# A change to a kernel

A Trainium2 kernel in Tile. Each change is traced through the code before it is run; then its result is given, and at the end why.

## The inputs

From the reference program:

~~~python
D_MODEL = 1024
BATCH = 1
SEQ = 512
DEPTH = 2
N_MIXERS = 2
N_A = (DEPTH + 1) // 2
N_B = DEPTH // 2
MLA_HEADS = 16
MLA_Q_RANK = 512
MLA_KV_RANK = 256
MLA_NOPE = 64
MLA_ROPE = 32
MLA_V = 64
MLA_IN = MLA_Q_RANK + MLA_KV_RANK + MLA_ROPE
DSA_HEADS = 16
DSA_KV_HEADS = 4
DSA_GROUP = DSA_HEADS // DSA_KV_HEADS
DSA_HEAD_DIM = 64
IDX_HEADS = 8
IDX_DIM = 64
TOPK_MAX = 256
DSA_IN = (DSA_HEADS * DSA_HEAD_DIM + 2 * DSA_KV_HEADS * DSA_HEAD_DIM
          + IDX_HEADS * IDX_DIM + IDX_DIM + IDX_HEADS)
MEM_LEN = 256
XA_HEADS = 4
XA_HEAD_DIM = D_MODEL // XA_HEADS
FFN_HIDDEN = -(-8 * D_MODEL // (3 * 256)) * 256
REL_BUCKETS = 32
REL_MAX_DIST = 128
Q_BLOCK = 128
ROPE_BASE = 10000.0
LN_EPS = 1e-5
RMS_EPS = 1e-6
ALPHA = (2 * DEPTH) ** 0.25
BETA = (8 * DEPTH) ** -0.25
kernel_name = "hybrid_mla_dsa_deepnorm_block"
gather_rows = jax.vmap(lambda table, idx: table[idx])
_drawn_inputs = setup_inputs
def setup_inputs(seed: int = 0) -> dict:
    key = jax.random.key(seed)
    ks = jax.random.split(key, 24)
    f32 = jnp.float32
    def w(k, shape, fan_in, scale=1.0):
        return jax.random.normal(k, shape, f32) * (fan_in ** -0.5) * scale
    x = jax.random.normal(ks[0], (BATCH, SEQ, D_MODEL), f32)
    mem = jax.random.normal(ks[1], (BATCH, MEM_LEN, D_MODEL), f32)
    offset = jax.random.randint(ks[2], (BATCH, 1), 0, 1024, dtype=jnp.int32)
    positions = (offset + jnp.arange(SEQ, dtype=jnp.int32)[None, :]).astype(jnp.int32)
    rel_bias = jax.random.normal(ks[3], (REL_BUCKETS, DSA_HEADS), f32) * 0.5
    return {
        "x": x,
        "mem": mem,
        "positions": positions,
        "rel_bias": rel_bias,
        "mla_w_in": w(ks[4], (N_A, D_MODEL, MLA_IN), D_MODEL),
        "mla_q_norm": 1.0 + 0.01 * jax.random.normal(ks[5], (N_A, MLA_Q_RANK), f32),
        "mla_w_uq": w(ks[6], (N_A, MLA_Q_RANK, MLA_HEADS * (MLA_NOPE + MLA_ROPE)), MLA_Q_RANK),
        "mla_kv_norm": 1.0 + 0.01 * jax.random.normal(ks[7], (N_A, MLA_KV_RANK), f32),
        "mla_w_ukv": w(ks[8], (N_A, MLA_KV_RANK, MLA_HEADS * (MLA_NOPE + MLA_V)), MLA_KV_RANK),
        "mla_w_o": w(ks[9], (N_A, MLA_HEADS * MLA_V, D_MODEL), MLA_HEADS * MLA_V, BETA),
        "dsa_w_in": w(ks[10], (N_B, D_MODEL, DSA_IN), D_MODEL),
        "dsa_w_o": w(ks[11], (N_B, DSA_HEADS * DSA_HEAD_DIM, D_MODEL), DSA_HEADS * DSA_HEAD_DIM, BETA),
        "xa_w_q": w(ks[12], (DEPTH, D_MODEL, D_MODEL), D_MODEL),
        "xa_w_kv": w(ks[13], (DEPTH, D_MODEL, 2 * D_MODEL), D_MODEL),
        "xa_w_o": w(ks[14], (DEPTH, D_MODEL, D_MODEL), D_MODEL, BETA),
        "ffn_w_in": w(ks[15], (DEPTH, D_MODEL, 2 * FFN_HIDDEN), D_MODEL),
        "ffn_w_down": w(ks[16], (DEPTH, FFN_HIDDEN, D_MODEL), FFN_HIDDEN, BETA),
        "ln_g": 1.0 + 0.01 * jax.random.normal(ks[17], (DEPTH, 3, D_MODEL), f32),
        "ln_b": 0.01 * jax.random.normal(ks[18], (DEPTH, 3, D_MODEL), f32),
    }
def setup_inputs(seed=0):
    import zlib
    import numpy as np
    out = dict(_drawn_inputs(seed))
    spreads = {}
    factors = {'mla_q_norm': 8.0, 'mla_kv_norm': 8.0}
    for name, (base, spread) in spreads.items():
        noise = np.random.default_rng([zlib.crc32(name.encode()), seed]).standard_normal(out[name].shape)
        drawn = base * np.exp(spread * noise) if base else spread * noise
        out[name] = __import__('jax').numpy.asarray(drawn.astype(out[name].dtype))
    for name, factor in factors.items():
        out[name] = (out[name] * factor).astype(out[name].dtype)
    return out
~~~

## The kernel

This version passes the check below. Parts that the changes do not touch are left out, as marked.

~~~python
import math
from contextlib import ExitStack
import numpy as np
import concourse.bass as bass
import concourse.tile as tile
from concourse import mybir
from concourse.masks import make_identity
from concourse._compat import with_exitstack
F32 = mybir.dt.float32
FR = mybir.dt.float32r
I32 = mybir.dt.int32
AF = mybir.ActivationFunctionType
ALU = mybir.AluOpType
AX = mybir.AxisListType
PSUM = bass.MemoryType.PSUM
DRAM = bass.MemoryType.DRAM
P = 128
S = 512
D = 1024
NT = S // P
NK = D // P
MEM = 256
FFN = 2816
NJ = FFN // P
FFN_GROUPS = ((0, 2), (2, 6), (6, 10), (10, 14), (14, 18), (18, 22))
NG = len(FFN_GROUPS) - 2
F0 = FFN_GROUPS[0][1] * P
FS = FFN_GROUPS[-1][0] * P
ALPHA = 4.0 ** 0.25
LN_EPS = 1e-5
RMS_EPS = 1e-6
BIG = 2.0 ** 100
TOPK = 128
GW = 640
WARM = 8
NV = 256 + 8 + 64
NC0 = 256 + 32 + 16
INV_FREQ = [1.0, 0.5623413324356079, 0.3162277638912201, 0.17782793939113617,
            0.10000000149011612, 0.05623413249850273, 0.03162277489900589, 0.017782794311642647,
            0.009999999776482582, 0.005623413249850273, 0.003162277629598975, 0.0017782794311642647,
            0.0010000000474974513, 0.000562341301701963, 0.0003162277571391314, 0.00017782794020604342]
BUCKET_LO = [0, 1, 2, 3, 4, 5, 6, 7, 8, 9, 10, 11, 12, 13, 14, 15, 16, 19, 21, 24, 27, 31, 35, 40,
             46, 52, 59, 67, 77, 87, 99, 113]
def _constants():
    c = np.zeros((P, 8), np.float32)
    r = np.arange(P)
    c[:, 0] = np.array(INV_FREQ, np.float32)[r % 16]
    sw = (r >= 64) & (r % 32 < 16)
    c[sw, 0] *= -1.0
    c[:64, 1] = 0.25
    c[:64, 2] = np.pi / 2
    lo = np.array(BUCKET_LO, np.float32)
    hi = np.concatenate([lo[1:], [np.float32(3e38)]])
    lo[0] = -3e38
    c[:, 3] = lo[r % 32]
    c[:, 4] = hi[r % 32]
    d = 511.0 - np.arange(GW)
    oh = ((d[None] >= lo[:, None]) & (d[None] < hi[:, None])).astype(np.float32)
    return c, oh
@with_exitstack
def tile_hybrid_mla_dsa_deepnorm_block(ctx: ExitStack, tc: tile.TileContext, A: dict, out: bass.AP):
    nc = tc.nc
    cp = ctx.enter_context(tc.tile_pool(name="cp", bufs=1))
    wp = ctx.enter_context(tc.tile_pool(name="wp", bufs=5))
    tp = ctx.enter_context(tc.tile_pool(name="tp", bufs=2))
    pp = ctx.enter_context(tc.tile_pool(name="pp", bufs=4, space=PSUM))
    dp = ctx.enter_context(tc.tile_pool(name="dp", bufs=1, space=DRAM))
    uid = [0]
    def nm(s):
        uid[0] += 1
        return f"{s}_{uid[0]}"
    def t2(dt=F32, shape=(P, 512)):
        return tp.tile(list(shape), dt, tag="t2", name=nm("t2"), bufs=39)
    def t8(dt=FR, shape=(P, 4, 512)):
        return tp.tile(list(shape), dt, tag="t8", name=nm("t8"), bufs=9)
    def small(n=1):
        return tp.tile([P, n], F32, tag="sm", name=nm("sm"), bufs=32)
    def bank(tag, shape=(P, 512)):
        return pp.tile(list(shape), F32, tag=tag, name=nm("ps"))
    def behind(ins):
        return tc.issue_after(ins.ins) if ins else ExitStack()
    low = [None]
    def split(h, l, src, eng=None, after=None):
        nc.scalar.copy(h, src)
        with behind(after):
            low[0] = (eng or nc.vector).tensor_tensor(l, src, h.bitcast(F32), op=ALU.subtract)
    def split_pe(h, l, ps):
        first = nc.scalar.copy(h, ps)
        nc.tensor.matmul(ps, identn, h, start=False, stop=True, skip_group_check=True)
        nc.scalar.copy(l, ps)
        return first
    def chunk(src, shape, eng=None, after=(None, None)):
        n = int(np.prod(shape[1:]))
        raw = wp.tile([P, 1024], F32, tag="raw", name=nm("raw"), bufs=3)
        with behind(after[0]):
            nc.sync.dma_start(raw[:, :n], src)
        h = wp.tile([P, 1024], FR, tag="wh", name=nm("wh"))
        l = wp.tile([P, 1024], FR, tag="wl", name=nm("wl"))
        split(h[:, :n], l[:, :n], raw[:, :n], eng, after[1])
        if len(shape) == 2:
            return h[:, :n], l[:, :n]
        k = shape[1]
        return (h[:, :n].rearrange("p (k m) -> p k m", k=k), l[:, :n].rearrange("p (k m) -> p k m", k=k))
    def mm3(ps, st, mv, start, stop, more=False):
        nc.tensor.matmul(ps, st[0], mv[0], start=start, stop=False, skip_group_check=more)
        nc.tensor.matmul(ps, st[0], mv[1], start=False, stop=False, skip_group_check=more)
        return nc.tensor.matmul(ps, st[1], mv[0], start=False, stop=stop, skip_group_check=more)
    ident = cp.tile([P, P], F32, name="ident")
    make_identity(nc, ident)
    warm = pp.tile([P, 512], F32, tag="b", name="warm")
    for _ in range(WARM):
        nc.tensor.matmul(warm[:, 0:P], ident, ident, start=True, stop=True)
    identr = cp.tile([P, P], FR, name="identr")
    nc.vector.tensor_copy(identr, ident)
    identn = cp.tile([P, P], FR, name="identn")
    nc.vector.tensor_scalar(identn, ident, -1.0, None, op0=ALU.mult)
    mask = t2()
    nc.gpsimd.memset(mask, 0.0)
    nc.gpsimd.affine_select(out=mask[:, 384:512], in_=mask[:, 384:512], pattern=[[-1, 128]],
                            compare_op=ALU.is_ge, fill=-BIG, base=0, channel_multiplier=1)
    cst = cp.tile([P, 8], F32, name="cst")
    mhalf = cp.tile([P, 1], F32, name="mhalf")
    nc.gpsimd.memset(mhalf, -0.5)
    X = [None, None]
    def x_of(tt):
        return X[tt // 2][:, tt % 2]
    def load_x(src):
        for i in range(2):
            X[i] = t8(F32, (P, 2, D))
            nc.sync.dma_start(X[i], src[2 * P * i:2 * P * i + 2 * P, :].rearrange("(t p) d -> p t d", p=P))
    xsp = dp.tile([S, D], F32, name="xsp")
    scr = dp.tile([5, 16, P, GW], F32, name="scr")
    vscr = dp.tile([16, GW], F32, name="vscr")
    flag = cp.tile([1, 1], I32, name="flag")
    ones = cp.tile([P, 1], F32, name="ones")
    nc.gpsimd.memset(ones, 1.0)
    def hi_lo(src, rows, cols):
        res = []
        for op, arg in ((ALU.arith_shift_right, 16), (ALU.bitwise_and, 0xFFFF)):
            i_ = t2(I32)
            f_ = t2()
            nc.vector.tensor_scalar(i_[:rows, :cols], src, arg, None, op0=op)
            nc.vector.tensor_copy(f_[:rows, :cols], i_[:rows, :cols])
            res.append(f_)
        return res
    raw_x = [t8(F32) for _ in range(2)]
    def threes(tag, dt, bufs=5):
        ts = [wp.tile([P, 1024], dt, tag=tag, name=nm(tag), bufs=bufs) for _ in range(3)]
        return [t[:, 0:3 * NC0].rearrange("p (k m) -> p k m", k=3) for t in ts]
    raw_w = threes("raw", F32, 3)
    xr = A["xT"].rearrange("c p (k t) -> c p k t", k=2)
    wr = A["w_ckv"].rearrange("p (k m) -> p k m", k=NK)
    for i, ks in enumerate((slice(0, 1), slice(1, 3))):
        nc.sync.dma_start(raw_x[0][:, i], xr[0, :, i])
        nc.scalar.dma_start(raw_w[0][:, ks], wr[:, ks])
    nc.sync.dma_start(raw_x[0][:, 2:4], xr[1])
    nc.scalar.dma_start(raw_w[1], wr[:, 3:6])
    nc.sync.dma_start(raw_x[1][:, 0:2], xr[2])
    nc.scalar.dma_start(raw_w[2][:, 0:2], wr[:, 6:8])
    nc.sync.dma_start(raw_x[1][:, 2:4], xr[3])
    posi = t2(I32)
    nc.sync.dma_start(posi, A["positions"].broadcast_to((P, S)))
    nc.sync.dma_start(cst, A["consts"])
    NR, NC = 73, 7
    def general_bias():
        yield
        pn = t2(I32)
        for i in range(2):
            nc.sync.dma_start(pn[:NR, NC * i:NC * i + NC], A["positions"][0, i:i + NR * NC].rearrange("(p c) -> p c", c=NC))
        fh, fl = hi_lo(pn[:NR, :2 * NC], NR, 2 * NC)
        dd = t2()
        for f_, o in ((fh, 0), (fl, NC)):
            nc.vector.tensor_tensor(dd[:NR, o:o + NC], f_[:NR, NC:2 * NC], f_[:NR, 0:NC], op=ALU.subtract)
        nc.vector.scalar_tensor_tensor(dd[:NR, 0:NC], dd[:NR, 0:NC], 65536.0, dd[:NR, NC:2 * NC], op0=ALU.mult, op1=ALU.add)
        nc.vector.tensor_scalar(dd[:NR, 0:NC], dd[:NR, 0:NC], 1.0, None, op0=ALU.not_equal)
# ... lines 176 to 185 left out
        r = nc.values_load(flag[0:1, 0:1], engines=(mybir.EngineType.Pool,), min_val=0, max_val=1)
        with tc.If(r != 0):
            pk_, pq_ = t2(I32), t2(I32)
            g.dma_start(pk_, A["positions"].broadcast_to((P, S)))
# ... lines 190 to 203 left out
            for qt in range(NT):
                c0 = 127 + 384 - 128 * qt
                for kb in range(qt + 1):
# ... lines 207 to 212 left out
                    for b in range(32):
                        now, nxt = ge[b % 2], ge[(b + 1) % 2]
                        if b < 31:
                            g.tensor_scalar(nxt, d, float(BUCKET_LO[b + 1]), None, op0=ALU.is_ge)
                            g.tensor_tensor(now, now, nxt, op=ALU.subtract)
                        for c in range(4):
                            dst = acc[c] if b == 0 else tmp
# ... lines 220 to 230 left out
    def bias_table():
        relb = t2()
        nc.sync.dma_start(relb[0:32, 0:16], A["rel_bias"])
        oh = t2()
        nc.sync.dma_start(oh[0:32], A["onehot"][:, 0:S])
        yield
        pb = bank("a")
        nc.tensor.matmul(pb[0:16], relb[0:32, 0:16], oh[0:32], start=True, stop=True)
        vb, vn = t2(), t2(F32, (P, GW - S))
        nc.scalar.mul(vb[0:16], pb[0:16], 8.0)
        nc.sync.dma_start(vscr[:, 0:S], vb[0:16])
        nc.gpsimd.memset(vn[0:16], -BIG)
        nc.sync.dma_start(vscr[:, S:GW], vn[0:16])
        yield
    def bias_rows(h):
        dst = scr[0, h]
        nc.sync.dma_start(bass.AP(tensor=dst.tensor, offset=dst.offset, ap=[[GW + 1, P], [1, GW - 1]]),
                          vscr[h:h + 1, 0:GW - 1].broadcast_to((P, GW - 1)))
    def rstd_of(var, scale, eps):
        a = small()
        nc.vector.tensor_scalar(a, var, scale, eps, op0=ALU.mult, op1=ALU.add)
        b = small()
        nc.gpsimd.tensor_tensor(b, a, mhalf, op=ALU.pow)
        return b
    def k_of(tiles, k):
        h, l = tiles[k // 4]
        return h[:, k % 4], l[:, k % 4]
    def load_ln(i, j):
        gb = t8(F32, (P, 2, D))
        nc.sync.dma_start(gb[:, 0], A["ln_g"][i, j:j + 1].broadcast_to((P, D)))
        nc.sync.dma_start(gb[:, 1], A["ln_b"][i, j:j + 1].broadcast_to((P, D)))
        return gb
    LASTS = (((0, 512), (512, 1024)), ((0, 768), (768, 1024)))
    TAIL = ((0, 256), (256, 512))
    class Norm:
        def __init__(self, gb, last=False, spill=False):
            self.gb, self.last, self.spill = gb, last, spill
            self.stats = {}
            self.XT = None if last else [(t8(), t8()) for _ in range(2)]
        def stat(self, tt, n, c0=0, c1=512):
            if tt not in self.stats:
                self.stats[tt] = small(24)
                self.ns = {**getattr(self, "ns", {}), tt: 0}
            i = self.ns[tt]
            self.ns[tt] += 1
            nc.vector.bn_stats(self.stats[tt][:, 6 * i:6 * i + 6], x_of(tt)[:, 512 * n + c0:512 * n + c1])
        def finish(self, tt):
            self.affine(tt)
            self.turn(tt)
        def affine(self, tt):
            mv = small(2)
            nc.vector.bn_aggr(mv, self.stats[tt][:, 0:6 * self.ns[tt]].rearrange("p (a b) -> p a b", b=6))
            rs = rstd_of(mv[:, 1:2], 1.0, LN_EPS)
            if self.last:
                for (c0, c1), eng in zip(LASTS[tt == NT - 1], (nc.vector, nc.gpsimd)):
                    sl = slice(c0, c1)
                    nc.vector.scalar_tensor_tensor(x_of(tt)[:, sl], x_of(tt)[:, sl], mv[:, 0:1], self.gb[:, 0, sl],
                                                   op0=ALU.subtract, op1=ALU.mult)
                for (c0, c1), eng in zip(LASTS[tt == NT - 1], (nc.vector, nc.gpsimd)):
                    sl = slice(c0, c1)
                    if eng is nc.vector:
                        eng.scalar_tensor_tensor(x_of(tt)[:, sl], x_of(tt)[:, sl], rs, self.gb[:, 1, sl],
                                                 op0=ALU.mult, op1=ALU.add)
                    else:
                        nc.scalar.mul(x_of(tt)[:, sl], x_of(tt)[:, sl], rs)
                        eng.tensor_tensor(x_of(tt)[:, sl], x_of(tt)[:, sl], self.gb[:, 1, sl], op=ALU.add)
                    nc.sync.dma_start(out[P * tt:P * tt + P, sl], x_of(tt)[:, sl])
                return
            for n in range(2):
                sl = slice(512 * n, 512 * n + 512)
                nc.vector.scalar_tensor_tensor(x_of(tt)[:, sl], x_of(tt)[:, sl], mv[:, 0:1], self.gb[:, 0, sl],
                                               op0=ALU.subtract, op1=ALU.mult)
                nc.vector.scalar_tensor_tensor(x_of(tt)[:, sl], x_of(tt)[:, sl], rs, self.gb[:, 1, sl],
                                               op0=ALU.mult, op1=ALU.add)
        def turn(self, tt, after=None):
            if self.last:
                return
            self.turned = after
            for n in range(2):
                pt = bank("b", (P, 4, P))
                with behind(after):
                    for k in range(4):
                        nc.tensor.transpose(pt[:, k], x_of(tt)[:, 512 * n + P * k:512 * n + P * k + P], ident)
                h, l = self.XT[n]
                split(h[:, :, P * tt:P * tt + P], l[:, :, P * tt:P * tt + P], pt)
            if self.spill:
                nc.sync.dma_start(xsp[P * tt:P * tt + P, :], x_of(tt))
    def residual(ps, tt, n, first, c0=0, c1=512):
        x = x_of(tt)[:, 512 * n + c0:512 * n + c1]
        ps = ps[:, c0:c1]
        if first:
            nc.vector.scalar_tensor_tensor(x, x, ALPHA, ps, op0=ALU.mult, op1=ALU.add)
        else:
            nc.vector.tensor_tensor(x, x, ps, op=ALU.add)
    def out_proj(src, w, kc, norm, first, pins=()):
        nk = 2 * kc
        def weights(n, c):
            pin = pins[kc * n + c] if pins else (None, None)
            return chunk(w(n, c), (P, 2, 512), nc.gpsimd if pin[1] else None, pin)
        for n in range(2):
            ws = [weights(n, c) for c in range(kc)] if n else None
            if n == 0:
                ps = [bank("b") for _ in range(NT)]
                for c in range(kc):
                    wh, wl = weights(n, c)
                    for i in range(2):
                        k = 2 * c + i
                        sh, sl = src(k)
                        for tt in range(NT):
                            ts_ = slice(P * tt, P * tt + P)
                            mm3(ps[tt], (sh[:, ts_], sl[:, ts_]), (wh[:, i], wl[:, i]), k == 0, k == nk - 1)
                for tt in range(NT):
                    residual(ps[tt], tt, n, first)
                    if norm:
                        norm.stat(tt, n)
            else:
                for tt in range(NT):
                    ts_ = slice(P * tt, P * tt + P)
                    parts = TAIL if norm.last and tt == NT - 1 else ((0, 512),)
                    for c0, c1 in parts:
                        p1 = bank("b")
                        for k in range(nk):
                            sh, sl = src(k)
                            wh, wl = ws[k // 2]
                            mm3(p1[:, c0:c1], (sh[:, ts_], sl[:, ts_]), (wh[:, k % 2, c0:c1], wl[:, k % 2, c0:c1]), k == 0, k == nk - 1)
                        early = len(parts) > 1
                        if tt and c0 == 0 and not early:
                            norm.finish(tt - 1)
                        residual(p1, tt, n, first, c0, c1)
                        norm.stat(tt, n, c0, c1)
                        if c0 == 0 and early:
                            norm.finish(tt - 1)
                norm.finish(NT - 1)
    def out_proj_tm(src, w, kc, norm):
        ws = [[chunk(w(n, c), (P, 2, 512)) for c in range(kc)] for n in range(2)]
        for tt in range(NT):
            ts_ = slice(P * tt, P * tt + P)
            def part(ps, n, k, c0, c1):
                sh, sl = src(k)
                wh, wl = ws[n][k // 2]
                return mm3(ps[:, c0:c1], (sh[:, ts_], sl[:, ts_]), (wh[:, k % 2, c0:c1], wl[:, k % 2, c0:c1]),
                           k == 0, k == 2 * kc - 1)
            first = [bank("b") for _ in range(2)] if tt == 0 else None
            if first:
                for k in range(2 * kc):
                    for n in range(2):
                        part(first[n], n, k, 0, 512)
            for n in range(2):
                parts = TAIL if n and norm.last and tt == NT - 1 else ((0, 512),)
                for c0, c1 in parts:
                    ps = first[n] if first else bank("b")
                    for k in range(0 if first else 2 * kc):
                        end = part(ps, n, k, c0, c1)
                        if tt > 1 and n == 0 and k == 1:
                            norm.turn(tt - 2, end)
                    if tt and n == 0:
                        norm.affine(tt - 1)
                    residual(ps, tt, n, False, c0, c1)
                    norm.stat(tt, n, c0, c1)
        norm.affine(NT - 1)
    HALVES = ((0, 256), (256, 512))
    def proj(ps, w, XT, cols):
        for k in range(NK):
            xh, xl = k_of(XT, k)
            end = mm3(ps[:, cols[0]:cols[1]], (w[0][:, k], w[1][:, k]),
                      (xh[:, cols[0]:cols[1]], xl[:, cols[0]:cols[1]]), k == 0, k == NK - 1)
        return end
    def proj_tiles(ws, XT, halves, norm=None):
        pss = [bank("a") for _ in ws]
        if halves:
            for cols in HALVES:
                for i, (ps, w) in enumerate(zip(pss, ws)):
                    end = proj(ps, w, XT, cols)
                    if norm and cols[0] == 0 and i in (0, 2):
                        norm.turn(2 + i // 2, end)
        else:
            for ps, w in zip(pss, ws):
                proj(ps, w, XT, (0, 512))
        return pss
    class Softmax:
        def __init__(self, parts):
            self.parts = parts
            self.nb, self.sm = small(4), small(4)
        def exp(self, i, src, scale, in1=None, after=None):
            Sx, nb = self.parts[i], self.nb[:, i:i + 1]
            if in1 is not None:
                nc.vector.tensor_tensor_reduce(out=Sx, in0=src, in1=in1, op0=ALU.add, op1=ALU.min,
                                               scale=-scale, scalar=3e38, accum_out=nb)
                src, scale = Sx, -1.0
            else:
                nc.vector.tensor_reduce(nb, src, axis=AX.X, op=ALU.max)
                nc.vector.tensor_scalar(nb, nb, -scale, None, op0=ALU.mult)
            with behind(after):
                nc.scalar.activation(Sx, src, AF.Exp, bias=nb, scale=scale, accum_out=self.sm[:, i:i + 1])
        def bcast(self, dst):
            rc = small(4)
            nc.vector.reciprocal(rc, self.sm)
            self.spread = nc.gpsimd.tensor_copy(dst, rc.unsqueeze(2).broadcast_to((P, 4, 64)))
            return self.parts
        def normalise(self):
            rc = small(4)
            nc.vector.reciprocal(rc, self.sm)
            for i, Sx in enumerate(self.parts):
                nc.vector.tensor_scalar(Sx, Sx, rc[:, i:i + 1], None, op0=ALU.mult)
            return self.parts
    def ts_of(tt):
        return slice(P * tt, P * tt + P)
    XT = [(t8(), t8()) for _ in range(2)]
# ... lines 439 to 441 left out
    def trig():
# ... lines 443 to 454 left out
        MAGIC = 1.5 * 2.0 ** 23
        for sh in (20, 10, 0):
            s = 2.0 ** sh
            if sh:
                with behind(low[0] if sh < 20 else None):
                    nc.vector.tensor_scalar(kk, ang, 1.0 / (two_pi * s), MAGIC, op0=ALU.mult, op1=ALU.add)
            else:
                nc.vector.tensor_scalar(kk, ang, 1.0 / two_pi, cst[:, 1:2], op0=ALU.mult, op1=ALU.add)
                nc.vector.tensor_scalar(kk, kk, MAGIC, None, op0=ALU.add)
            nc.vector.tensor_scalar(kk, kk, MAGIC, None, op0=ALU.subtract)
            for q in pieces:
                nc.vector.scalar_tensor_tensor(ang, kk, -q * s, ang, op0=ALU.mult, op1=ALU.add)
# ... lines 467 to 481 left out
    for c in range(4):
# ... lines 483 to 491 left out
        for i in range(2):
            k = 2 * c + i
            xh, xl = k_of(XT, k)
            for tt in range(NT):
                ts_ = ts_of(tt)
                mm3(ps2[tt][:, 0:NC0], (xh[:, ts_], xl[:, ts_]), (whs[k // 3][:, k % 3], wls[k // 3][:, k % 3]),
                    k == 0, k == NK - 1)
    steps = trig()
    next(steps)
    krs = []
    for tt in range(NT):
# ... lines 503 to 507 left out
    gq, gkv = t2(), t2()
    nc.sync.dma_start(gq, A["q_norm"].broadcast_to((P, 512)))
    nc.sync.dma_start(gkv[:, 0:256], A["kv_norm"].broadcast_to((P, 256)))
    pk = t2()
    wcq = [chunk(A["w_cq"][c], (P, 2, 512)) for c in range(4)]
    next(steps)
    def rope_key():
        pkb = bank("a")
        for tt in range(NT):
            nc.tensor.transpose(pkb[:, ts_of(tt)], krs[tt].rearrange("p a b c -> p (a b c)"), ident)
        nc.scalar.copy(pk, pkb)
    def rms_t(ps, n, tt, g, dst):
        jk = t2()
        ss = small()
        nc.scalar.activation(jk[:, :n], ps[:, :n], AF.Square, accum_out=ss)
        rs = rstd_of(ss, 1.0 / n, RMS_EPS)
        cn = t2()
        nc.vector.scalar_tensor_tensor(cn[:, :n], ps[:, :n], rs, g, op0=ALU.mult, op1=ALU.mult)
        pt = bank("b", (P, 4, P))
        for k in range(n // P):
            nc.tensor.transpose(pt[:, k], cn[:, P * k:P * k + P], ident)
        ts_ = slice(P * tt, P * tt + P)
        split(dst[0][:, :, ts_], dst[1][:, :, ts_], pt[:, 0:n // P])
    MSC = 96.0 ** -0.5
    wts = {}
    V = {}
    OF = {}
# ... lines 535 to 549 left out
    for tt in range(NT):
# ... lines 551 to 559 left out
        if tt:
            rms_t(ps2[tt], 256, tt, gkv[:, 0:256], ckv)
            rms_t(psq[tt - 1], 512, tt - 1, gq, cq)
            if tt < 3:
                next(steps)
        if tt == 2:
            ka = t2()
# ... lines 567 to 574 left out
    for i, k8 in enumerate(K8):
        if i == 0:
            nc.scalar.copy(k8[0:64, 2], ka[0:64])
            nc.scalar.copy(k8[64:128, 0], ka[0:64])
            nc.vector.tensor_tensor(k8[0:64, 3], ka[0:64], k8[0:64, 2].bitcast(F32), op=ALU.subtract)
            nc.vector.tensor_tensor(k8[64:128, 1], ka[0:64], k8[0:64, 2].bitcast(F32), op=ALU.subtract)
        else:
            nc.gpsimd.tensor_copy(k8[0:64, 2:4], K8[0][0:64, 2:4].bitcast(F32))
# ... lines 583 to 607 left out
    def mla_scores(h, q):
# ... lines 609 to 612 left out
        for qt in range(NT):
            n = P * (qt + 1)
            N = max(n, 256)
# ... lines 616 to 620 left out
    def mla_t(h, sx):
# ... lines 622 to 624 left out
        of, rb = OF[pr]
        Ss = sx.bcast(rb[:, :, e])
        PT = []
# ... lines 628 to 640 left out
    def mla_pv(h, PT):
        pr, e = h // 2, h % 2
        of, rb = OF[pr]
        po = bank("a")
        for kb in range(NT):
            Ph, Pl = PT[kb]
            m0 = min(P * kb, 256)
            vst = V[h // 4][:, kb, h % 4]
            nc.tensor.matmul(po[:, m0:], vst, Ph[:, m0:], start=(kb == 0), stop=False)
            nc.tensor.matmul(po[:, m0:], vst, Pl[:, m0:], start=False, stop=(kb == NT - 1))
        tmp = t2()
        nc.scalar.copy(tmp[0:64], po[64:128])
# ... lines 653 to 664 left out
    table = bias_table()
    next(table)
    OT8 = (t8(), t8())
    qs = {0: mla_proj(0), 1: mla_proj(1)}
    Ss = {0: mla_scores(0, qs[0])}
    qs[2] = mla_proj(2)
    for h in range(16):
        PT = mla_t(h, Ss.pop(h))
# ... lines 673 to 679 left out
        if h == 0:
            next(table)
        else:
            bias_rows(h - 1)
    bias_rows(15)
    load_x(A["x"])
    def load_mem():
        m = []
        for c in range(2):
            raw = wp.tile([P, 4, 256], F32, tag="raw", name=nm("raw"), bufs=3)
            nc.sync.dma_start(raw, A["memT"][c])
            for i in range(2):
                h, l = t2(FR, (P, 2, 256)), t2(FR, (P, 2, 256))
                split(h, l, raw[:, 2 * i:2 * i + 2])
                m += [(h[:, 0], l[:, 0]), (h[:, 1], l[:, 1])]
        return m
# ... lines 696 to 718 left out
    def cross(i, XT, m, kv0):
        OT = []
        kvs = {0: kv0}
        pairs = []
        steps = iter(())
        def more(n):
            for _ in range(n):
                next(steps, None)
        def q_proj(hd):
            ws = [chunk(A["xa_q"][i, 2 * hd + dt], (P, NK, P)) for dt in range(2)]
            pq = proj_tiles(ws, XT, hd == 0)
            Q = []
            for dt in range(2):
                q = (t2(FR), t2(FR))
                split(q[0], q[1], pq[dt])
                Q.append(q)
            return Q
        def scores(hd, Q):
            Kt = kvs[hd][0]
            Sp = [t2(), t2()]
            sx = Softmax([Sp[qt // 2][:, 256 * (qt % 2):256 * (qt % 2) + 256] for qt in range(NT)])
            for qt in range(NT):
                ps = bank("b" if hd < 2 else "a")
                ts_ = slice(P * qt, P * qt + P)
                for dt in range(2):
                    mm3(ps[:, 0:256], (Q[dt][0][:, ts_], Q[dt][1][:, ts_]), (Kt[0][:, dt], Kt[1][:, dt]), dt == 0, dt == 1)
                sx.exp(qt, ps[:, 0:256], 1.0 / 16.0)
            return sx
        def turned(sx):
            Ss = sx.normalise()
            PT = []
            for mb in range(2):
                pt = bank("a")
                for qt in range(NT):
                    nc.tensor.transpose(pt[:, P * qt:P * qt + P], Ss[qt][:, P * mb:P * mb + P], ident)
                p_ = (t2(FR), t2(FR))
                split(p_[0], p_[1], pt)
                PT.append(p_)
            return PT
# ... lines 758 to 774 left out
                pairs.append(sp_operands(*eo))
        Q = q_proj(0)
        for hd in range(4):
            if hd == 1:
                W = sp_weights(A["xa_og"][i])
            Ss = scores(hd, Q)
            if hd < 3:
                more(1)
                Q = q_proj(hd + 1)
                more(2)
            else:
                more(3)
            PT = turned(Ss)
            if hd < 3:
                more(1)
                kvs[hd + 1] = xa_kv(i, hd + 1, m)
                more(1)
            else:
                more(3)
            pv(hd, PT)
            if hd == 1:
                steps = sp_steps(pairs, W, set())
                more(1)
            elif hd == 2:
                more(1)
        for _ in steps:
            pass
        return OT
    def sp_operands(e, o):
        lo, hi = slice(0, 256), slice(256, 512)
        s12, s34 = t2(), t2()
        g = nc.gpsimd
        a11, oh, ol = t2(FR), t2(FR), t2(FR)
        split(a11[:, lo], a11[:, hi], e[:, lo])
        split(oh, ol, o)
        g.tensor_tensor(s12[:, lo], e[:, hi], o[:, hi], op=ALU.add)
        g.tensor_tensor(s12[:, hi], s12[:, lo], e[:, lo], op=ALU.subtract)
        g.tensor_tensor(s34[:, lo], e[:, lo], e[:, hi], op=ALU.subtract)
        g.tensor_tensor(s34[:, hi], o[:, lo], s12[:, hi], op=ALU.subtract)
        s12h, s12l, s34h, s34l = t2(FR), t2(FR), t2(FR), t2(FR)
        split(s12h, s12l, s12)
        split(s34h, s34l, s34)
        return {"A11": (a11[:, lo], a11[:, hi]), "A12": (oh[:, lo], ol[:, lo]), "A22": (oh[:, hi], ol[:, hi]),
                "S1": (s12h[:, lo], s12l[:, lo]), "S2": (s12h[:, hi], s12l[:, hi]),
                "S3": (s34h[:, lo], s34l[:, lo]), "S4": (s34h[:, hi], s34l[:, hi])}
    def sp_weights(src, after=None):
        if src.shape[1] == 4:
            r1, r3 = t8(F32), t8(F32)
            nc.sync.dma_start(r1, src)
            B11, B12, B22, B21, T2, T3 = [r1[:, i] for i in range(4)] + [r3[:, i] for i in range(2)]
        else:
            r1, r2, r3 = t8(F32), t8(F32), t8(F32)
            nc.sync.dma_start(r1, src[:, 0:4])
            nc.sync.dma_start(r2, src[:, 4:8])
            B11, B12, B22, B21, T2, T3 = [r[:, 2 * i:2 * i + 2].rearrange("p a b -> p (a b)")
                                          for r in (r1, r2, r3) for i in range(2)]
        g = nc.gpsimd
        with behind(after):
            g.tensor_tensor(T3, B22, B12, op=ALU.subtract)
        g.tensor_tensor(B12, B12, B11, op=ALU.subtract)
        g.tensor_tensor(T2, B22, B12, op=ALU.subtract)
        return {"B11": B11, "T1": B12, "B22": B22, "B21": B21, "T2": T2, "T3": T3}
    def sp_steps(pairs, W, touched):
        c1, c2 = [bank("b"), bank("b")], [bank("b"), bank("b")]
        def radd(ps, tt, n):
            x = x_of(tt)[:, 512 * n:512 * n + 512]
            if (tt, n) in touched:
                nc.vector.tensor_tensor(x, x, ps, op=ALU.add)
            else:
                nc.vector.scalar_tensor_tensor(x, x, ALPHA, ps, op0=ALU.mult, op1=ALU.add)
                touched.add((tt, n))
        prods = (("A11", "B11", c1, True, (0, 0)), ("A12", "B21", c2, True, (0, 0)),
                 ("S2", "T2", c1, False, (0, 1)), ("S1", "T1", c2, True, (2, 1)),
                 ("S4", "B22", c2, False, (0, 1)), ("S3", "T3", c1, False, (2, 1)),
                 ("A22", "T4", c1, False, (2, 0)))
        for op, wn, ps, start, (t0, n) in prods:
            h = wp.tile([P, 1024], FR, tag="wh", name=nm("wh"))
            l = wp.tile([P, 1024], FR, tag="wl", name=nm("wl"))
            m = 512 * len(pairs)
            split(h[:, :m], l[:, :m], W[wn])
            if wn == "B21":
                nc.gpsimd.tensor_tensor(W["B21"], W["B21"], W["T2"], op=ALU.subtract)
                W["T4"] = W["B21"]
            yield
            for t in range(2):
                ts_ = slice(P * t, P * t + P)
                for i, pr in enumerate(pairs):
                    cs = slice(512 * i, 512 * i + 512)
                    mm3(ps[t], (pr[op][0][:, ts_], pr[op][1][:, ts_]), (h[:, cs], l[:, cs]),
                        start and i == 0, i == len(pairs) - 1, not start)
                radd(ps[t], t0 + t, n)
            yield
    def ffn(i, prev, norm_of, between=None):
        XT = prev.XT
        touched = set()
        steps = iter(())
        def gate(pg, pu):
            sg = t2()
            nc.scalar.activation(sg, pg, AF.Silu)
            nc.vector.tensor_tensor(sg, pu, sg, op=ALU.mult)
            if last:
                hh = (t2(FR), t2(FR))
                split(hh[0], hh[1], sg)
                H.append(hh)
            return sg
        H = []
        for gi, (j0, j1) in enumerate(FFN_GROUPS):
            last = gi == len(FFN_GROUPS) - 1
            if between:
                next(between, None)
            pairs = []
            if gi and not last:
                W = sp_weights(A["ffn_dg"][i, gi - 1])
            for j in range(j0, j1, 2):
                if j == 0:
                    ws = [chunk(A["ffn_in"][i, jj, gu], (P, NK, P), nc.gpsimd if jj + gu == 1 else None)
                          for jj in (j, j + 1) for gu in range(2)]
                    pss = proj_tiles(ws, XT, True, prev)
                    W = sp_weights(A["ffn_d0"][i], prev.turned)
                    eo = [gate(pss[2 * jj], pss[2 * jj + 1]) for jj in range(2)]
                else:
                    eo = []
                    for jj in (j, j + 1):
                        pgu = []
                        for gu in range(2):
                            w = chunk(A["ffn_in"][i, jj, gu], (P, NK, P))
                            next(steps, None)
                            ps = bank("a")
                            proj(ps, w, XT, (0, 512))
                            next(steps, None)
                            pgu.append(ps)
                        eo.append(gate(*pgu))
                if not last:
                    pairs.append(sp_operands(*eo))
            if not last:
                steps = sp_steps(pairs, W, touched)
        norm = norm_of()
        out_proj_tm(lambda k: H[k], lambda n, c: A["ffn_dl"][i, n, c], len(H) // 2, norm)
        return norm
    norm = Norm(load_ln(0, 0))
    out_proj(lambda k: OTs[k], lambda n, c: A["mla_o"][n, c], 4, norm, True)
    mem = load_mem()
    kv0 = xa_kv(0, 0, mem)
    OT = cross(0, norm.XT, mem, kv0)
    norm = Norm(load_ln(0, 1))
    out_proj_tm(lambda k: OT[k], lambda n, c: A["xa_o"][0, n, c], 2, norm)
    norm = ffn(0, norm, lambda: Norm(load_ln(0, 2), spill=True), general_bias())
    r = nc.values_load(flag[0:1, 0:1], engines=(mybir.EngineType.SP,), min_val=0, max_val=1)
    XT = norm.XT
    def stack_q(ps, QA, QB):
        nc.scalar.copy(QA[0:64], ps[0:64])
        nc.scalar.copy(QB[64:128], ps[64:128])
        nc.vector.tensor_tensor(QA[64:128], ps[0:64], QA[0:64].bitcast(F32), op=ALU.subtract)
        nc.vector.tensor_tensor(QB[0:64], ps[64:128], QB[64:128].bitcast(F32), op=ALU.subtract)
    def stack_q_pool(ps, QA, QB):
        f = t2()
        nc.scalar.copy(f, ps)
        nc.scalar.copy(QA[0:64], ps[0:64])
        nc.scalar.copy(QB[64:128], ps[64:128])
        nc.gpsimd.tensor_tensor(QA[64:128], f[0:64], QA[0:64].bitcast(F32), op=ALU.subtract)
        nc.gpsimd.tensor_tensor(QB[0:64], f[64:128], QB[64:128].bitcast(F32), op=ALU.subtract)
    wvs = [chunk(A["w_vi"][:, NV * k0:NV * k1], (P, k1 - k0, NV), nc.gpsimd if k0 == 3 else None)
           for k0, k1 in ((0, 3), (3, 6), (6, 8))]
    VD = t8(FR, (P, 4, 4, P))
    pk = bank("b")
    wi = cp.tile([P, NT, 8], F32, name="wi")
    for tt in range(NT):
        pv = bank("a")
        ts_ = slice(P * tt, P * tt + P)
        for k in range(NK):
            xh, xl = k_of(XT, k)
            w = wvs[k // 3]
            end = mm3(pv[:, 0:NV], (xh[:, ts_], xl[:, ts_]), (w[0][:, k % 3], w[1][:, k % 3]), k == 0, k == NK - 1)
            if (tt, k) in ((0, NK - 1), (2, NK // 2 - 1)):
                norm.turn(2 + tt // 2, end)
        pv4 = pv[:, 0:256].rearrange("p (g d) -> p g d", g=4)
        split(VD[:, tt, :, 0:64], VD[:, tt, :, 64:128], pv4)
        nc.vector.tensor_scalar(wi[:, tt], pv[:, 256:264], 8.0 ** -0.5, None, op0=ALU.mult)
        ki = t2(F32, (P, 2, 64))
        nc.scalar.copy(ki, pv[:, 264:NV].unsqueeze(1).broadcast_to((P, 2, 64)))
        nc.tensor.transpose(pk[:, ts_], ki.rearrange("p a b -> p (a b)"), ident)
    KIA, KIB = t2(FR), t2(FR)
    split(KIA, KIB, pk)
    masks = [None] + [t2() for _ in range(1, NT)]
    for j in range(4):
# ... lines 960 to 963 left out
        for qt in range(1, NT):
# ... lines 965 to 967 left out
            for e in range(2):
                h = 2 * j + e
                ps = bank("b")
                nc.tensor.matmul(ps[:, :n], qi[e][:, ts_], KIA[:, :n], start=True, stop=False)
                nc.tensor.matmul(ps[:, :n], qi[e][:, ts_], KIB[:, :n], start=False, stop=True)
                rl = t2()
                nc.scalar.activation(rl[:, :n], ps[:, :n], AF.Relu, scale=0.125)
# ... lines 975 to 982 left out
    MK = t8()
    def topk(qt, its):
        n = P * (qt + 1)
        acc = masks[qt]
        for it in its:
            m8 = tp.tile([P, 8], F32, tag="m8", name=nm("m8"), bufs=4)
            nc.vector.max(out=m8, in_=acc[:, :n])
            nc.vector.match_replace(out=acc[:, :n], in_to_replace=m8, in_values=acc[:, :n], imm_value=-3e38)
        if its[-1] < TOPK // 8 - 1:
            return
        mk = MK[:, qt]
        nc.vector.tensor_scalar(mk[:, :n], acc[:, :n], -2e38, -BIG, op0=ALU.is_gt, op1=ALU.mult)
        masks[qt] = mk
    todo = [(qt, [i]) for qt in range(1, NT) for i in range(TOPK // 8)]
    NTK, NTI = 5, 1
    KA, KB = [], []
    for j in range(2):
        for _ in range(2):
            topk(*todo.pop(0))
        (pk,) = proj_tiles([chunk(A["w_k"][j], (P, NK, P), nc.gpsimd)], XT, False)
        kt_ = t8()
        for e in range(2):
# ... lines 1005 to 1008 left out
            ref = ka[64 * e:64 * e + 64].bitcast(F32)
            nc.vector.tensor_tensor(kb[64 * e:64 * e + 64], src, ref, op=ALU.subtract)
            nc.scalar.copy(kb[64 - 64 * e:128 - 64 * e], kb[64 * e:64 * e + 64].bitcast(F32))
            KA.append(ka)
            KB.append(kb)
    def dsa_bias(qt, g):
# ... lines 1015 to 1021 left out
        for i, bt in enumerate(bts):
            read = nc.sync.dma_start(bt[:, :, 0:n],
                                     scr[bass.ds(r * (1 + qt), 1), 4 * g + m * i:4 * g + m * i + m, :,
                                         c0:c0 + n].rearrange("a h p k -> p (a h) k"))
# ... lines 1026 to 1030 left out
    def dsa_scores(qt, g):
        n = P * (qt + 1)
        N = max(n, 256)
# ... lines 1034 to 1036 left out
        for i in range(4):
            ps = bank("b")
            if qt:
                nc.tensor.matmul(ps[:, :N], identr, masks[qt][:, :N], start=True, stop=False)
            nc.tensor.matmul(ps[:, :N], Q[4 * g + i][:, ts_], KA[g][:, :N], start=qt == 0, stop=False)
            nc.tensor.matmul(ps[:, :N], Q[4 * g + i][:, ts_], KB[g][:, :N], start=False, stop=True)
            sx.exp(i, ps[:, :n], 0.125, bt[i], copies[-1] if copies else None)
        return sx
    def dsa_t(qt, g, sx):
# ... lines 1046 to 1048 left out
        PT = []
# ... lines 1050 to 1061 left out
    def dsa_pv(qt, g, rb, PT):
# ... lines 1063 to 1071 left out
        for kb in range(qt + 1):
            nc.tensor.matmul(po, VD[:, kb, g], PT[kb][0], start=(kb == 0), stop=False)
            nc.tensor.matmul(po, VD[:, kb, g], PT[kb][1], start=False, stop=(kb == qt))
        tmp = t2()
        nc.scalar.copy(tmp[0:64], po[64:128])
        OF = t2(F32, (P, 2, P))
# ... lines 1078 to 1085 left out
        for i in range(2):
            oh_, ol_ = OTd[2 * g + i]
            if qt < 3:
                nc.gpsimd.tensor_copy(oh_[:, ts_], OF[:, i])
                nc.gpsimd.tensor_tensor(ol_[:, ts_], OF[:, i], oh_[:, ts_].bitcast(F32), op=ALU.subtract)
            else:
                split(oh_[:, ts_], ol_[:, ts_], OF[:, i])
    items = [(qt, g) for qt in range(NT) for g in range(4)]
    LA = 12
    Ss, PT = {}, {}
    def run_s(i):
        if i < 16:
            Ss[i] = dsa_scores(*items[i])
    def run_t(i):
        PT[i] = dsa_t(*items[i], Ss.pop(i))
    steps = {3: "s0", 4: "t0 s1", 5: "p0 t1", 6: "s2 p1", 7: "t2"}
    def run(word):
        kind, i = word[0], int(word[1:])
        if kind == "p":
            dsa_pv(*items[i], *PT.pop(i))
        else:
            (run_s if kind == "s" else run_t)(i)
    for j in range(8):
        if j < 5:
            first_bias.append(dsa_bias(j // 4, j % 4))
        for _ in range(min(NTK, len(todo))):
            topk(*todo.pop(0))
        (pq,) = proj_tiles([chunk(A["w_q"][j], (P, NK, P), nc.gpsimd)], XT, False)
        if j < 2:
            qa, qb = q8[:, 2 * j], q8[:, 2 * j + 1]
# ... lines 1116 to 1118 left out
        Q += [qa, qb]
        for word in steps.get(j, "").split():
            run(word)
    run_s(4)
# ... lines 1123 to 1142 left out
    OT = cross(1, norm.XT, mem, kv0)
    norm = Norm(load_ln(1, 1))
    out_proj_tm(lambda k: OT[k], lambda n, c: A["xa_o"][1, n, c], 2, norm)
    ffn(1, norm, lambda: Norm(load_ln(1, 2), last=True))
def _fm(w):
    k, m = w.shape
    return w.reshape(k // P, P, m // P, P).transpose(2, 1, 0, 3).reshape(m // P, P, k)
def _tm(w, kk, n):
    k, m = w.shape
    return w.reshape(k // (P * kk), kk, P, m // n, n).transpose(3, 0, 2, 1, 4).reshape(m // n, k // (P * kk), P, kk * n)
def _quarters(w, pairs):
    w = w.reshape(-1, pairs, 2, P, 2, 512)
    q = [w[:, :, a, :, b].transpose(0, 2, 1, 3) for a, b in ((0, 0), (0, 1), (1, 1), (1, 0))]
    return np.concatenate(q, 2)
def layout(inputs):
    I = {k: np.asarray(v) for k, v in inputs.items()}
# ... lines 1159 to 1194 left out
    f["ffn_in"] = np.stack([np.stack([_fm(I["ffn_w_in"][i][:, :FFN]), _fm(I["ffn_w_in"][i][:, FFN:])], 1) for i in range(2)])
    f["ffn_dg"] = np.stack([_quarters(I["ffn_w_down"][i][F0:FS], 2) for i in range(2)])
    f["ffn_d0"] = np.stack([_quarters(I["ffn_w_down"][i][:F0], 1)[0] for i in range(2)])
    f["ffn_dl"] = np.stack([_tm(I["ffn_w_down"][i][FS:], 2, 512) for i in range(2)])
    f["ln_g"] = I["ln_g"]
# ... lines 1200 to 1202 left out
def kernel(**inputs):
    import concourse.bacc as _bacc
    from concourse.bass_utils import run_bass_kernel_spmd as _run
    f = layout(inputs)
    nc = _bacc.Bacc("TRN2", target_bir_lowering=False, num_devices=1)
    arrays = {f"in_{k}_dram": v for k, v in f.items()}
    A = {k: nc.dram_tensor(f"in_{k}_dram", v.shape, mybir.dt.from_np(v.dtype), kind="ExternalInput").ap()
         for k, v in f.items()}
    out = nc.dram_tensor("out_0_dram", (S, D), F32, kind="ExternalOutput").ap()
    with tile.TileContext(nc) as tc:
        tile_hybrid_mla_dsa_deepnorm_block(tc, A, out)
    r = _run(nc, [arrays], core_ids=[0])
    return r.results[0]["out_0_dram"].reshape(1, S, D)
~~~

## The check

Each version is built for the chip and then run in the instruction-level simulator with its race detector on. The run must end, and the outputs must be finite and agree with the reference within bounds. A version can fail by a data race, a semaphore race, a deadlock, NaN or inf, wrong values, a read of memory that it has not written, or a refusal by the build. The simulator fills memory that was never written with NaN and refuses most reads of bytes that still belong to an earlier tile. Tile gives a tile its slot at its first write; tiles of one tag take their slots in the order in which the code first writes them, while other ready work may be reordered; a deadlock over slots is found when the kernel is built. The race detector takes semaphore waits and drains, with what follows from them, as order. Queue order serves between TensorE's matmuls and transposes, except in the row-tile case below; on another engine it does not order a compute instruction's write after an earlier compute instruction's read, whatever the distance. It also counts as data races, when nothing orders them, two engines on one PSUM bank and 32-partition quadrant, reads included; two matmuls from different row tiles of one tiling mode into one bank and quadrant; and two Pool instructions in which different Q7 cores both read or both write the same 16 partitions, the cores being counted from each operand's start partition. A wait on an engine's compute instruction covers its earlier compute instructions. Most reads of SBUF or PSUM bytes last written under another tensor's name are refused, padding included.

## Change 1, to the kernel above

~~~diff
--- before.py
+++ after.py
@@ -79,7 +79,7 @@
         return pp.tile(list(shape), F32, tag=tag, name=nm("ps"))
     def behind(ins):
         return tc.issue_after(ins.ins) if ins else ExitStack()
-    low = [None]
+    low, load = [None], [None]
     def split(h, l, src, eng=None, after=None):
         nc.scalar.copy(h, src)
         with behind(after):
@@ -93,7 +93,7 @@
         n = int(np.prod(shape[1:]))
         raw = wp.tile([P, 1024], F32, tag="raw", name=nm("raw"), bufs=3)
         with behind(after[0]):
-            nc.sync.dma_start(raw[:, :n], src)
+            load[0] = nc.sync.dma_start(raw[:, :n], src)
         h = wp.tile([P, 1024], FR, tag="wh", name=nm("wh"))
         l = wp.tile([P, 1024], FR, tag="wl", name=nm("wl"))
         split(h[:, :n], l[:, :n], raw[:, :n], eng, after[1])
@@ -305,7 +305,6 @@
         def turn(self, tt, after=None):
             if self.last:
                 return
-            self.turned = after
             for n in range(2):
                 pt = bank("b", (P, 4, P))
                 with behind(after):
@@ -820,7 +819,8 @@
     def sp_weights(src, after=None):
         if src.shape[1] == 4:
             r1, r3 = t8(F32), t8(F32)
-            nc.sync.dma_start(r1, src)
+            with behind(after):
+                nc.sync.dma_start(r1, src)
             B11, B12, B22, B21, T2, T3 = [r1[:, i] for i in range(4)] + [r3[:, i] for i in range(2)]
         else:
             r1, r2, r3 = t8(F32), t8(F32), t8(F32)
@@ -829,8 +829,7 @@
             B11, B12, B22, B21, T2, T3 = [r[:, 2 * i:2 * i + 2].rearrange("p a b -> p (a b)")
                                           for r in (r1, r2, r3) for i in range(2)]
         g = nc.gpsimd
-        with behind(after):
-            g.tensor_tensor(T3, B22, B12, op=ALU.subtract)
+        g.tensor_tensor(T3, B22, B12, op=ALU.subtract)
         g.tensor_tensor(B12, B12, B11, op=ALU.subtract)
         g.tensor_tensor(T2, B22, B12, op=ALU.subtract)
         return {"B11": B11, "T1": B12, "B22": B22, "B21": B21, "T2": T2, "T3": T3}
@@ -883,14 +882,16 @@
             if between:
                 next(between, None)
             pairs = []
-            if gi and not last:
-                W = sp_weights(A["ffn_dg"][i, gi - 1])
+            first = gi == 1
+            if gi == 0:
+                W = {}
+            elif not last:
+                WN = sp_weights(A["ffn_dg"][i, gi - 1])
             for j in range(j0, j1, 2):
                 if j == 0:
                     ws = [chunk(A["ffn_in"][i, jj, gu], (P, NK, P), nc.gpsimd if jj + gu == 1 else None)
                           for jj in (j, j + 1) for gu in range(2)]
                     pss = proj_tiles(ws, XT, True, prev)
-                    W = sp_weights(A["ffn_d0"][i], prev.turned)
                     eo = [gate(pss[2 * jj], pss[2 * jj + 1]) for jj in range(2)]
                 else:
                     eo = []
@@ -898,15 +899,22 @@
                         pgu = []
                         for gu in range(2):
                             w = chunk(A["ffn_in"][i, jj, gu], (P, NK, P))
-                            next(steps, None)
+                            if first and gu:
+                                W.update(sp_weights(A["ffn_d0"][i], load[0]))
+                                first = False
+                            if not first:
+                                next(steps, None)
                             ps = bank("a")
                             proj(ps, w, XT, (0, 512))
-                            next(steps, None)
+                            if not first:
+                                next(steps, None)
                             pgu.append(ps)
                         eo.append(gate(*pgu))
                 if not last:
                     pairs.append(sp_operands(*eo))
             if not last:
+                if gi:
+                    W = WN
                 steps = sp_steps(pairs, W, touched)
         norm = norm_of()
         out_proj_tm(lambda k: H[k], lambda n, c: A["ffn_dl"][i, n, c], len(H) // 2, norm)
~~~

### Trace

1. The hunks in order.
 - `low, load = [None], [None]`: a new one-element list, `load`.
 - `chunk`: `load[0]` keeps the SP DMA into the newest `raw` tile.
 - `turn`: `self.turned` is removed.
 - `sp_weights`, 4-wide branch: the DMA into `r1` (tag `t8`) now sits in `behind(after)`.
 - `sp_weights`, tail: the Pool subtraction into `T3` loses `behind(after)`.
 - `ffn` head: `W = {}` at gi = 0; groups 1 to 4 put their weights in `WN`.
 - `ffn`, j == 0: the `ffn_d0` load is removed.
 - `ffn`, inner loop: `W.update(sp_weights(A["ffn_d0"][i], load[0]))` at the first gu = 1 of group 1, and `next(steps)` is skipped before that.
 - `ffn` group end: `if gi: W = WN`.

2. Names. Is `load[0]` set when it is read? `w = chunk(...)` with gu = 1 is the line directly before the update, so `load[0]` is that chunk's SP DMA. `behind(ins)` takes `ins.ins` and adds an edge on that instruction's engine. The `r1` DMA is also issued from `nc.sync`, so the edge runs from earlier to later on one queue and cannot be circular by itself. `prev.turned` had a single printed reader, which is removed too.

3. Does the group 0 generator see an empty dict? `sp_steps(pairs, W, touched)` at the end of gi = 0 is a generator, so nothing in it runs until `next`. It holds the same object that `W.update` fills. `W = WN` at the end of gi = 1 only rebinds the name. At the first `next`, `W["B11"]` exists. The keys returned (B11, T1, B22, B21, T2, T3) cover `prods`, and `T4` is set in the B21 step. No KeyError.

4. Step count. Group 1 is (2, 6): four values of jj times two gu give 8 chunks, hence 16 `next` calls. The first chunk (jj = 2, gu = 0) skips both, leaving 14. `prods` has 7 entries with two yields each, 14 in all, and the last `radd` comes before the 14th yield. Group 0's products are therefore complete, though exactly so. Groups 2 to 4 have 16 calls for 14 yields.

5. Operands of the moved work. `B22`, `B12` and `T3` are F32 SBUF slices of `r1` and `r3`. Pool reads SBUF only, which is legal. The true dependency of the `T3` subtraction on the `r1` DMA is tracked by Tile, so dropping `behind` loses no data dependency. There is no race here.

6. Slots of tag `t8`: `bufs=9`. Which tiles are live when ffn(0) reaches group 1? `X[0]` and `X[1]` come from `load_x`, and every `radd` and every later residual updates them: 2. `prev.XT` is `[(t8(), t8()) for _ in range(2)]`: 4, read by `proj(ps, w, XT, (0, 512))` up to the last group, gi = 5. That makes 6 tiles that cannot be released during group 1, whatever the state of `gb` and the hidden lines.

7. First writes in group 1 after the change. `WN = sp_weights(A["ffn_dg"][0, 0])` comes first. `_quarters(..., 2)` concatenates four quarters of 2 rows on axis 2, so the slice has shape (128, 8, 512) and the else branch runs. The DMA into `r1` is tile 7, the DMA into `r2` is tile 8, and the Pool write of `T3` in `r3` is tile 9. All nine slots are taken. Two chunks later the update writes `ffn_d0`, of shape (128, 4, 512): the DMA into its `r1` is tile 10, and the Pool write into its `r3` is tile 11.

8. Can any of the nine be freed before tile 10 is needed?
 - The three `WN` tiles are last read by the `split(h[:, :m], l[:, :m], W[wn])` calls of group 1's generator, which is created at the end of gi = 1 and advanced in gi = 2.
 - Those splits write new `wh`/`wl` tiles. Their first writes follow, in code order within those tags, the `wh`/`wl` tiles of group 0's products, and those need `W["B11"]` from tile 10.
 - `XT` is needed for projections through gi = 5. Their `chunk` tiles also use `wh`/`wl` and queue behind group 0's product tiles.
 - `X` is written by group 0's own `radd`, so it is not free.
 Every releaser therefore waits, through tag order, on tile 10, and tile 10 waits on a release.

9. Could the scheduler place `ffn_d0` first, since other ready work may be reordered? Tiles of one tag are first written in code order, and the code writes `WN`'s r1, r2 and r3 before `ffn_d0`'s r1. Reordering cannot swap them.

10. Does the same total of 11 not also occur in the earlier code? There `ffn_d0` was written in gi = 0: 6 + 2 = 8, then dg's `r1` was the ninth. Dg's `r2` waited for `ffn_d0`'s tiles, which group 0's products in gi = 1 release without needing dg. The wait there ends. Here the set needed later holds the slots of the set needed first, so the wait has no end.

11. Remaining places. PSUM tags `a` and `b` keep their tiles and order: `c1`, `c2` take four `b` banks at the first `next`, one chunk later than before, after the turn banks of `prev`. SBUF sizes do not change, as no tag or `bufs` is altered. The hidden part of `general_bias` cannot lower the count of six.

12. Weighing. The naming, the lazy dict, the 14 steps and the Pool operands all close. The slot cycle on `t8` in the first ffn call is certain on any schedule that keeps the tag order, and it would be met while the kernel is built, before any value is computed. The forecast is a deadlock over slots.

Verdict before the run: it deadlocks (chance of passing: 3 in 100).

### Result

The version deadlocked.

~~~text
DeadlockException: Deadlock detected!
Tile t8_1063_4749 (needed by I-4751, InstDMACopy from kernel.py::823) is waiting for a slot of tag 't8' of pool 'tp' (bufs=9); all of that tag's slots are held by t8_1053_4704, t8_1054_4705, t8_1055_4706, t8_658_2508, t8_659_2510, t8_971_4191, t8_972_4192, t8_973_4193, t8_974_4194.
Tile raw_1101_4953 (needed by I-4954, InstDMACopy from kernel.py::96) is waiting for a slot of tag 'raw' of pool 'wp' (bufs=3); all of that tag's slots are held by raw_1073_4799, raw_1079_4843, raw_1095_4910.
If the tiles on a line above must be live at the same time, raise bufs= for their tag or give some of them another tag.
  line 1220, in kernel: with tile.TileContext(nc) as tc:
~~~

## Trying a fix

Steps 7 to 9 found it: t8_1063_4749 (line 823) is the `ffn_d0` `r1`, and t8_1053_4704 to t8_1055_4706 are the three `WN` tiles written first. The `raw` line follows from it. In group 1, `WN` must be written after `ffn_d0`.

~~~diff
--- before.py
+++ after.py
@@ -886,5 +886,5 @@
             if gi == 0:
                 W = {}
-            elif not last:
+            elif gi > 1 and not last:
                 WN = sp_weights(A["ffn_dg"][i, gi - 1])
             for j in range(j0, j1, 2):
@@ -902,4 +902,5 @@
                             if first and gu:
                                 W.update(sp_weights(A["ffn_d0"][i], load[0]))
+                                WN = sp_weights(A["ffn_dg"][i, gi - 1])
                                 first = False
                             if not first:
~~~

Six tiles plus two for `ffn_d0` make eight, and the first `WN` tile is the ninth. The other two wait for group 0's products, which need no `WN`; their 14 steps still fit the 14 calls. `WN` is set before `W = WN`. The remaining risk is slot pressure in `t2` or `wh` from products one chunk later; all precede group 1's second `sp_operands`, so a pass is likely. Chance of passing: 86 in 100.

The patched version passed the check.

The run confirms that writing `ffn_d0` before `WN` in group 1 ends the slot cycle, and that the remaining `t2` and `wh` pressure is met; the patched version was not run on a chip. The patch cures the fault. It gives up only the place of the `ffn_dg` load at the head of group 1, which now follows `ffn_d0`; the delayed `ffn_d0` load stays. Groups 2 to 4 keep their order and need no mending.

## Why change 1 failed

The rule that decides the case is Tile's: first writes within a tag keep code order, so a set of tiles that is needed later must not take the slots of a set whose use alone frees them. The slot count comes from the code and the message. Before the change, loading `ffn_d0` in group 0 gave it its slots ahead of `ffn_dg`.

On a chip. The build stops while the instructions are being ordered, so no program exists and nothing reaches a chip.

The trace in hindsight. Steps 6 to 9 decided it and hold: six tiles that stay live, three taken by `WN`, a tenth whose absence blocks every release, and a tag order that the scheduler cannot swap. The nine holders in the message match that count, with no `t8` tile of `general_bias` among them. Step 11 is wrong on when `c1` and `c2` take their `b` banks: `bank` is called at the first `next`, but a slot is taken at a tile's first write, which for `c1` comes in the second `next` and for `c2` in the fourth. The verdict does not rest on this. Step 10's account of the earlier order is supported by the kernel's pass before the change and by the patched version, which restores that order. The message names the `with tile.TileContext(nc) as tc:` line alone, so the deadlock was raised on leaving that block: the kernel's Python had run to its end, and the names of step 2 and the keys of step 3 had resolved. The results of steps 4 and 5 were not reached; the patched version keeps those lines, with step 4's 14 calls for 14 yields, and passed.

To carry over. When the first write of a tile is moved past that of another tile of the same pool tag, recount the tag's live tiles at the new place. If they exceed `bufs`, check that enough of the tiles written earlier can be released without the one that has to wait.
